# A change to a kernel

A Trainium2 kernel in Tile. Each change is traced through the code before it is run; then its result is given, and at the end why.

## The inputs

From the reference program:

~~~python
D_MODEL = 1024
BATCH = 1
SEQ = 256
DEPTH = 2
N_A_LAYERS = DEPTH // 2
N_B_LAYERS = DEPTH - N_A_LAYERS
MLSTM_HEADS = 4
MLSTM_INNER = 2 * D_MODEL
MLSTM_HEAD_DIM = MLSTM_INNER // MLSTM_HEADS
CONV_WIDTH = 4
MLSTM_CHUNK = 128
ATTN_HEADS = 16
ATTN_HEAD_DIM = D_MODEL // ATTN_HEADS
MOBA_BLOCK = 256
MOBA_TOPK = 3
MOBA_QCHUNK = 32
N_EXPERTS = 16
N_GROUPS = 4
EXPERTS_PER_GROUP = N_EXPERTS // N_GROUPS
MOE_TOPK = 2
D_FF_EXPERT = 512
MOE_ROW_BLOCK = 256
DEEPNORM_ALPHA = (2.0 * DEPTH) ** 0.25
DEEPNORM_BETA = (8.0 * DEPTH) ** -0.25
LN_EPS = 1e-5
N_MOD_PER_LAYER = 6
kernel_name = 'hybrid_mlstm_moba_groupmoe'
~~~

The reference program's inputs, by name, type and shape:

~~~text
x: float32 [1, 256, 1024]
c: float32 [1, 1024]
w_ada: float32 [1024, 14336]
b_ada: float32 [14336]
ln_g: float32 [2, 2, 1024]
ln_b: float32 [2, 2, 1024]
a_w_in: float32 [1, 1024, 4096]
a_conv_w: float32 [1, 4, 2048]
a_conv_b: float32 [1, 2048]
a_wq: float32 [1, 4, 512, 512]
a_wk: float32 [1, 4, 512, 512]
a_wv: float32 [1, 4, 512, 512]
a_w_if: float32 [1, 2048, 8]
a_b_if: float32 [1, 8]
a_gn_g: float32 [1, 2048]
a_skip: float32 [1, 2048]
a_w_out: float32 [1, 2048, 1024]
b_w_kv: float32 [1024, 2048]
b_wq: float32 [1, 1024, 1024]
b_wo: float32 [1, 1024, 1024]
moe_w_router: float32 [1024, 16]
moe_b_router: float32 [16]
moe_w_gate: float32 [2, 16, 1024, 512]
moe_w_up: float32 [2, 16, 1024, 512]
moe_w_down: float32 [2, 16, 512, 1024]
~~~

## The kernel

This version passes the check below. Parts that the changes do not touch are left out, as marked.

~~~python
from collections import deque
from contextlib import ExitStack
import numpy as np
import concourse.bass as bass
import concourse.tile as tile
from concourse import mybir
F32 = mybir.dt.float32
F32R = mybir.dt.float32r
BF16 = mybir.dt.bfloat16
I32 = mybir.dt.int32
AF = mybir.ActivationFunctionType
OP = mybir.AluOpType
AX = mybir.AxisListType
PSUM = bass.MemoryType.PSUM
P = 128
D = 1024
S = 256
NT = S // P
KD = D // P
DI = 2048
KI = DI // P
NH = 4
DH = DI // NH
AH = 16
E = 16
NG = 4
SLOTS = 64
ALPHA = (2.0 * 2) ** 0.25
EPS = 1e-5
RING = 10
RING2 = 18
EXTRA = 4
RATE = (0.25, 0.33, 0.33)
PAIRS = ((2, 5, 8), (12, 13, 46)), ((8, 11, 20),)
WA = 3
WB = 3
AHEAD = 100
FIRST = 300
QZ = 3
SMALL = 1
LATE = 2
WARM = 5, 4
PIN = True
S0 = 1
GROUPS = 3
START = dict(p=1, P=0)
SEQ = "dddpPd1xsd0dss", "dddpPd1xsd0dss", "dddpPd1xsd0dss"
FILL = 8, 4, 14
LEAD = 1, 4
PE_ORDER = 1, 0, 4, 3, 2
LAST = (0, 256), (256, 256), (512, 256), (768, 256)
PAST = 4
AT = 2, 6
BACC = dict(dynamic_dma_scratch_size=1024)
BIG = 1e30
PAD = 8, 48, 56
def _columns(groups):
    at, span, o = {}, [], 0
    for g, names in enumerate(groups):
        o0 = o
        for n, w in names:
            at[n] = (g, o - o0, w)
            o += w
        span.append((o0, o - o0))
    return at, span, o
PC, PC_SPAN, NPC = _columns(((("c", KD), ("bada", 112), ("lng", 32), ("lnb", 32), ("wr", KD * E), ("br", E)),
                             (("wif", KI * 8), ("cb", KI), ("gn", KI), ("skip", KI), ("cw", 4 * KI), ("bif", 2))))
CS, CS_SPAN, NCS = _columns(((("ident", P), ("sel4", 1), ("iota", SLOTS), ("selr", E), ("pick", 28), ("low", 1)),
                             (("hide", S), ("before", P), ("self", 12)), (("dist", 384),)))
def constants():
# ... lines 71 to 73 left out
    def put(name, v):
        g, o, w = CS[name]
        o += CS_SPAN[g][0]
        a[:, o:o + w] = v
# ... lines 78 to 88 left out
    for q in range(4):
        m[32 * q, 24 + q] = m[32 * q + 16, 24 + q] = 1
    put("pick", m)
    put("low", -((p % 32) // 16))
    m = np.zeros((P, 12))
    for g in range(4):
# ... lines 95 to 104 left out
class Ordered:
    pinned = False
    def __init__(self, tc, engine):
        self.tc, self.engine = tc, engine
    def __getattr__(self, name):
        f = getattr(self.engine, name)
        if not self.pinned:
            return f
        def g(*a, **kw):
            return self.tc.keep_in_program_order(f(*a, **kw))
        return g
class Blocks:
    def __init__(self, parts):
        self.parts = parts
    def __getitem__(self, key):
        p, k, n = key
        size = self.parts[0].shape[1]
        i, j = (k, k + 1) if isinstance(k, int) else (k.start, k.stop)
        assert (j - 1) // size == i // size
        return self.parts[i // size][p, i % size if isinstance(k, int) else slice(i % size, (j - 1) % size + 1), n]
def body(tc, **aps):
    with ExitStack() as ctx:
        _body(ctx, tc, **aps)
def _body(ctx, tc, x, w_ada, a_w_in, a_wq, a_wk, a_wv, a_w_out, b_w_kv, b_wq, b_wo, moe_w_gate, moe_w_up,
          moe_w_down, pc, rows, cst, out):
    nc = tc.nc
    V, A, T = [Ordered(tc, e) for e in (nc.vector, nc.scalar, nc.tensor)]
    G = nc.gpsimd
    keep = ctx.enter_context(tc.tile_pool(name="keep", bufs=1))
    small = ctx.enter_context(tc.tile_pool(name="small", bufs=2))
    keep.tile([P, PAD[0]], F32, name="pad")
    ctx.enter_context(tc.tile_pool(name="edge", bufs=1, side="right")).tile([P, PAD[2]], F32, name="padr")
    ring = ctx.enter_context(tc.tile_pool(name="ring", bufs=RING * 2))
    psA = ctx.enter_context(tc.tile_pool(name="psA", bufs=4, space=PSUM))
    psB = ctx.enter_context(tc.tile_pool(name="psB", bufs=4, space=PSUM))
    def bankA(name):
        return psA.tile([P, 512], F32, tag="A", name=name)
    def bankB(name):
        return psB.tile([P, 512], F32, tag="B", name=name)
    cs = {0: keep.tile([P, CS_SPAN[0][1]], F32, name="cs")}
    pk = {0: keep.tile([P, PC_SPAN[0][1]], F32, name="pk")}
    xt = keep.tile([P, NT, D], F32, name="xt")
    lnr = keep.tile([P, 512], F32R, name="lnr")
    pick = keep.tile([P, 28], F32R, name="pick")
    nc.sync.dma_start(pk[0][:, 0:KD], pc[:, 0:KD])
    def load_x(q):
        nc.sync.dma_start(xt[:, :, 256 * q:256 * q + 256], x[:, 256 * q:256 * q + 256].rearrange("(t p) d -> p t d", p=P))
    def C(name):
        g, o, w = CS[name]
        return cs[g][:, o:o + w]
    def K(name):
        g, o, w = PC[name]
        return pk[g][:, o:o + w]
    def load_group(pool, tiles, spans, src, g, queue=A):
        o, w = spans[g]
        tiles[g] = pool.tile([P, w], F32, name=f"group{len(tiles)}_{w}")
        queue.dma_start(tiles[g], src[:, o:o + w])
    ident = C("ident")
    more, plan = deque(), deque()
    work = []
    count = [0]
    def pieces(name, *srcs):
        count[0] += 1
        srcs = [src.rearrange("(k p) n -> p k n", p=P) for src in srcs]
        _, k, n = srcs[0].shape
        m = min(1024 // n, k)
        parts = [[] for _ in srcs]
        for i in range(k // m):
            for z, src in enumerate(srcs):
                pool = ring
                if plan and plan[0]:
                    pool = more[0]
                    more.rotate(-1)
                plan.rotate(-1)
                parts[z].append(pool.tile([P, m, n], F32, tag="w", name=f"{name}_{z}{i}"))
                nc.sync.dma_start(parts[z][i], src[:, m * i:m * i + m, :])
        return [Blocks(v) for v in parts]
    def piece(name, src):
        return pieces(name, src)[0]
    def more_rings(stack, n, name, side=None, lead=0):
        new = [stack.enter_context(tc.tile_pool(name=f"{name}{i}", bufs=1, side=side, reuse_waits="tile")) for i in range(n)]
        more.extendleft(new if side is None else new[::-1])
        make_plan(lead)
        def end():
            for p in new:
                more.remove(p)
            make_plan(0)
        stack.callback(end)
    def make_plan(lead):
        plan.clear()
        if more:
            n, m = 2 * RING + len(more) - lead, len(more)
            plan.extend([0] * lead + [(i + 1) * m // n - i * m // n for i in range(n)])
    def room(name, n):
        return [ring.tile([P, 1024], F32, tag="w", name=f"{name}{i}") for i in range(n)]
    def cols(w, j, name):
        v = [piece(f"{name}_{i}", w[512 * i:512 * i + 512, 512 * j:512 * j + 512]) for i in range(2)]
        return lambda k: v[k // 4][:, k % 4:k % 4 + 2, :]
    def split(pool, src, name, dst=None, low=None):
        if dst is None:
            dst = pool.tile([P, 2, 2, 512], F32R, tag="whl", name=name)
        with tc.high_priority(AHEAD):
            A.copy(dst[:, 0], src)
            (low or V).tensor_tensor(dst[:, 1], src, dst[:, 0].bitcast(F32), op=OP.subtract)
        return [(dst[:, 0, i, :], dst[:, 1, i, :]) for i in range(2)]
    def split_to(hi, lo, src):
        A.copy(hi, src)
        V.tensor_tensor(lo, src, hi.bitcast(F32), op=OP.subtract)
    def mm3(ps, l, r, start, stop):
        T.matmul(ps, l[0], r[0], start=start, stop=False, skip_group_check=True)
        T.matmul(ps, l[0], r[1], start=False, stop=False, skip_group_check=True)
        T.matmul(ps, l[1], r[0], start=False, stop=stop, skip_group_check=True)
    def block_cm(banks, w, act, start, stop):
        for c in range(4):
            o = banks[c // 2][:, 256 * (c % 2):256 * (c % 2) + 256]
            mm3(o, tuple(v[:, P * c:P * c + P] for v in w), act, start and c % 2 == 0, stop)
    def dense_cm(pool, w, ks, act, banks, name, part=None):
        for i in range(0, len(ks), 2):
            if part is not None and i not in part:
                continue
            pump()
            ws = split(pool, w(ks[i]), f"{name}{ks[i]}")
            for z in range(2):
                if z:
                    pump()
                block_cm(banks, ws[z], act(i + z), i + z == 0, i + z == len(ks) - 1)
    def dense_tm(pool, w, ks, act, banks, name):
        for i in range(0, len(ks), 2):
            pump()
            ws = split(pool, w(ks[i]), f"{name}{ks[i]}")
            for z in range(2):
                if z:
                    pump()
                for t in range(NT):
                    mm3(banks[t], act(i + z, t), ws[z], i + z == 0, i + z == len(ks) - 1)
    mod = keep.tile([P, 14, KD], F32, name="mod")
    coef = keep.tile([P, 8, KD], F32, name="coef")
    csil = K("c")
    epsc = keep.tile([P, 1], F32, name="epsc")
    warm = keep.tile([P, 1], F32, name="warm")
    wr = keep.tile([P, KD * E + E], F32, name="wr")
    rb = keep.tile([P, 2 * E], F32, name="rb")
    G.memset(wr, 0.0)
    ones = keep.tile([P, 1], F32, name="ones")
    G.memset(ones, 1.0)
    A.activation(epsc, ones, AF.Silu)
    G.memset(epsc, EPS)
    A.activation(csil, csil, AF.Silu)
    gaterow = {}
    before = keep.tile([P, P], BF16, name="before")
    onesq = keep.tile([P, 1], BF16, name="onesq")
    G.memset(onesq, 1.0)
    def stay_warm(n, name):
        if n:
            ps = bankB(f"warm{name}")
        for _ in range(n):
            tc.keep_in_program_order(T.matmul(ps, onesq.to_broadcast([P, P]), onesq.to_broadcast([P, 512]), start=True, stop=True))
    def shared(name):
        return keep.tile([P, 512], F32, tag="shared", name=name)
    def ada_load(j, k):
        return piece(f"ada{j}_{k}", w_ada[P * k:P * k + P, D * j:D * j + D])[:, 0, :]
    def ada_columns(j, n, ps):
        mr = small.tile([P, P * n], F32, tag=("cv" if n == 2 else "lntmp"), name=f"mr{j}")
        A.copy(mr, ps)
        yield 0
        yield 0
        pt = bankB(f"adat{j}")
        for b in range(n):
            T.transpose(pt[:, P * b:P * b + P], mr[:, P * b:P * b + P], ident)
        o = slice(KD * j, KD * j + 4 * n)
        V.tensor_tensor(mod.rearrange("p j k -> p (j k)")[:, o].rearrange("p (g b) -> p g b", g=4),
                        pt[:, 0:P * n].rearrange("p (b g z) -> p g b z", b=n, g=4)[:, :, :, 0],
                        K("bada")[:, o].rearrange("p (g b) -> p g b", g=4), op=OP.add)
    def ada_vector(j, delay=3):
        acc = work[0].tile([P, D], F32, tag="adacc", name=f"adacc{j}")
        for k in range(KD):
            w, c = ada_load(j, k), csil[:, k:k + 1]
            if k == 0:
                V.tensor_scalar(acc, w, c, None, op0=OP.mult)
            else:
                V.scalar_tensor_tensor(acc, w, c, acc, op0=OP.mult, op1=OP.add)
            yield 1
        for _ in range(delay):
            yield 0
        ps = bankB(f"adaps{j}")
        for g in range(4):
            T.matmul(ps[32 * g:32 * g + 32, 0:256], ones.to_broadcast([P, 32]), acc[:, 256 * g:256 * g + 256], start=True, stop=True)
        busy.clear()
        yield from ada_columns(j, 2, ps[:, 0:256])
    def ada_pair(j, i):
        ps = bankB(f"adapp{j}")
        for k in range(KD):
            w = [ada_load(v, k) for v in (j, i)]
            for g in range(4):
                T.matmul(ps[32 * g:32 * g + 32, :], csil[:, k:k + 1].to_broadcast([P, 32]), w[g // 2][:, 512 * (g % 2):512 * (g % 2) + 512],
                         start=(k == 0), stop=(k == KD - 1))
            if k % 2:
                yield 0
        if i == j + 1:
            yield from ada_columns(j, 4, ps)
        else:
            hl = keep.tile([P, 512], F32R, tag="shared", name=f"mr{j}")
            A.copy(hl, ps)
            V.scalar_tensor_tensor(hl, hl.bitcast(F32), C("low"), ps, op0=OP.mult, op1=OP.add)
            gaterow[j], gaterow[i] = (hl, 0), (hl, 2)
    todo, tail, pairs, busy = deque(), deque(), deque(), []
    rate = [1.0, 0.0]
    pumps = [0]
    def step(g):
        try:
            return next(g)
        except StopIteration:
            return None
    def pump():
        for p in list(tail):
            if step(p[1]) is None:
                tail.remove(p)
        while pairs and pairs[0][2] <= pumps[0]:
            tail.append(pairs.popleft())
        pumps[0] += 1
        rate[1] = min(rate[1] + rate[0], 2.0)
        while todo and rate[1] >= 1 and busy[:1] in ([], [todo[0][0]]):
            r = step(todo[0][1])
            if r:
                busy[:] = [todo[0][0]]
                rate[1] -= r
            else:
                tail.append(todo.popleft())
    def ada_all(js=range(14)):
        for q in (tail, todo, pairs):
            for p in [p for p in q if set(p[0]) & set(js)]:
                for _ in p[1]:
                    pass
                q.remove(p)
    def queue(js, r, ps):
        rate[0] = r
        pumps[0] = 0
        todo.extend(((j,), ada_vector(j)) for j in js)
        pairs.extend(((j, i), ada_pair(j, i), n) for j, i, n in ps)
    def gate_rows(j):
        gt = keep.tile([P, D], F32, tag="gate", name=f"gate{j}")
        hl, g = gaterow[j]
        for h in range(2):
            pg = bankB(f"adag{j}_{h}")
            for r, v in ((16 + 2 * (j // 3) + h, lnr), (24 + g + h, hl)):
                T.matmul(pg, pick[:, r:r + 1].to_broadcast([P, P]), v, start=(v is lnr), stop=(v is hl))
            A.activation(gt[:, 512 * h:512 * h + 512], pg, AF.Identity, bias=ones)
        return gt
    def coefs(i, ln, jsh, ks=slice(0, KD)):
        sc = coef[:, 2 * i, :]
        sh = coef[:, 2 * i + 1, :]
        V.tensor_scalar(sc[:, ks], mod[:, jsh + 1, ks], 1.0, None, op0=OP.add)
        if ln is None:
            V.tensor_copy(sh[:, ks], mod[:, jsh, ks])
        else:
            V.tensor_tensor(sh, sc, K("lnb")[:, 8 * ln:8 * ln + 8], op=OP.mult)
            V.tensor_tensor(sh, sh, mod[:, jsh, :], op=OP.add)
            V.tensor_tensor(sc, sc, K("lng")[:, 8 * ln:8 * ln + 8], op=OP.mult)
        return sc, sh
    def before_moe(layer):
# ... lines 365 to 369 left out
        t = small.tile([P, 2, KD, E], F32, tag="cv", name=f"wrt{layer}")
        for z, m in enumerate((sc, sh)):
            V.tensor_tensor(t[:, z], wk, m.unsqueeze(2).to_broadcast([P, KD, E]), op=OP.mult)
        ps = bankB(f"rb{layer}")
        T.matmul(ps[:, 0:2 * KD * E], ones.to_broadcast([P, P]), t.rearrange("p z k e -> p (z k e)"), start=True, stop=True)
        V.tensor_reduce(rb.rearrange("p (z e) -> p z e", z=2), ps[:, 0:2 * KD * E].rearrange("p (z k e) -> p z e k", z=2, k=KD),
                        axis=AX.X, op=OP.add)
        V.scalar_tensor_tensor(wr[:, 0:KD * E].rearrange("p (k e) -> p k e", e=E), rb[:, 0:E].unsqueeze(1).to_broadcast([P, KD, E]),
                               -1.0 / D, t[:, 0], op0=OP.mult, op1=OP.add)
        return gate
    def ln_rows(ln, t, scale):
        for q in range(2):
            for h in range(2):
                A.activation(t[q][:, 512 * h:512 * h + 512], ln_bank(ln, q, h, bankB), AF.Copy, scale=scale)
        return t
    def ln_bank(ln, q, h, bank):
        pg = bank(f"lnps{ln}_{q}_{h}")
        r = 8 * q + 2 * ln + h
        T.matmul(pg, pick[:, r:r + 1].to_broadcast([P, P]), lnr, start=True, stop=True)
        return pg
    def transposed(src, name, k2):
        pt = bankB(f"{name}{k2}")
        for kk in range(2):
            k = 2 * k2 + kk
            for t in range(NT):
                T.transpose(pt[:, 256 * kk + P * t:256 * kk + P * t + P], src[:, t, P * k:P * k + P], ident)
        return pt
    def modulated(src, emit, name):
        for k2 in range(KD // 2):
            pt = transposed(src, name, k2)
            for kk in range(2):
                emit(2 * k2 + kk, pt[:, 256 * kk:256 * kk + 256], k2 % 2)
    def affine(dst, ps, sc, sh, k, odd):
        if odd:
            V.tensor_scalar(dst, ps, sc[:, k:k + 1], sh[:, k:k + 1], op0=OP.mult, op1=OP.add)
        else:
            A.activation(dst, ps, AF.Identity, bias=sh[:, k:k + 1], scale=sc[:, k:k + 1])
    def affine_split(hi, lo, sc, sh, nm):
        def emit(k, ps, odd):
            t = small.tile([P, S], F32, tag="cv", name=f"{nm}{k}")
            affine(t, ps, sc, sh, k, odd)
            split_to(hi[:, k, :], lo[:, k, :], t)
        return emit
    def preload(func):
        ins = A.activation(warm, epsc, func)
        tc.keep_in_program_order(ins)
        return ins.ins
    def rstd_of(dst, var):
        A.activation(dst, var, AF.Sqrt, bias=epsc)
        V.reciprocal(dst, dst)
    def add_gated(t, o, n, y, gate, name, dst=xt):
        c = slice(o, o + n)
        tmp = small.tile([P, 512], F32, tag="lntmp", name=f"lntmp{name}{t}{o}")[:, 0:n]
        V.tensor_tensor(tmp, y, gate[:, c], op=OP.mult)
        V.tensor_tensor(dst[:, t, c], dst[:, t, c], tmp, op=OP.add)
    def ln_stats(src, t, name):
        st = small.tile([P, 4, 6], F32, tag="lnst", name=f"lnst{name}{t}")
        mv = small.tile([P, 2], F32, tag="lnmv", name=f"lnmv{name}{t}")
        rs = small.tile([P, 1], F32, tag="lnrs", name=f"lnrs{name}{t}")
        for i in range(4):
            V.bn_stats(st[:, i, :], src[:, t, 256 * i:256 * i + 256])
        V.bn_aggr(mv, st)
        rstd_of(rs, mv[:, 1:2])
        return mv[:, 0:1], rs
    def normalise(src, t, st, on_act=False):
        if on_act:
            nb = small.tile([P, 1], F32, tag="lnnb", name=f"lnnb{count[0]}_{t}")
            V.scalar_tensor_tensor(nb, st[0], -1.0, st[1], op0=OP.mult, op1=OP.mult)
            return A.activation(xt[:, t, :], src[:, t, :], AF.Identity, bias=nb, scale=st[1])
        return V.tensor_scalar(xt[:, t, :], src[:, t, :], st[0], st[1], op0=OP.subtract, op1=OP.mult)
    def ln_affine(h):
        c = slice(512 * h, 512 * h + 512)
        pg, pb_ = [ln_bank(1, q, h, bankB) for q in range(2)]
        for t in range(NT):
            V.scalar_tensor_tensor(xt[:, t, c], xt[:, t, c], ALPHA, pg, op0=OP.mult, op1=OP.mult)
            V.scalar_tensor_tensor(xt[:, t, c], pb_, ALPHA, xt[:, t, c], op0=OP.mult, op1=OP.add)
    actx = ExitStack()
    wsp = actx.enter_context(tc.tile_pool(name="wsp", bufs=WA))
    work.append(actx.enter_context(tc.tile_pool(name="worka", bufs=1)))
    pa = actx.enter_context(tc.tile_pool(name="pa", bufs=1))
    pe = actx.enter_context(tc.tile_pool(name="pe", bufs=1))
    ph = pe.tile([P, KD, S], F32R, tag="hh", name="hh")
    xc, vall = {}, {}
    for n in PE_ORDER:
        if n == 4:
            pl_ = pe.tile([P, KD, S], F32R, name="hl")
        else:
            xc[n] = pe.tile([P, 4, S], F32, tag=f"xc{n}", name=f"xc{n}")
            vall[n] = pe.tile([P, NT, DH], F32, tag=f"v{n}", name=f"v{n}")
    ptx = ExitStack()
    pt1 = ptx.enter_context(tc.tile_pool(name="pt", bufs=1, side="right"))
    sT = pe.tile([P, NH, 384], F32, name="sT")
# ... lines 462 to 466 left out
    def start_ada_load(q):
        for m in (1, 0):
            wada[m, q] = piece(f"ada{m}_{q}", w_ada[:, D * m + 256 * q:D * m + 256 * q + 256])
            if m and q == 0:
                nc.sync.dma_start(cs[0][:, 0:P + 1], cst[:, 0:P + 1])
                load_x(0)
                nc.sync.dma_start(pk[0][:, KD:], pc[:, KD:PC_SPAN[0][1]])
            elif m:
                load_x(q)
    def start_sum(q, m):
        w = wada[m, q]
        ps = bankB(f"adas{m}_{q}")
        acc = [pa.tile([P, 256], F32, tag="kq"[m], name=f"adacs{m}_{q}")]
# ... lines 480 to 488 left out
    def start_mod(q, m):
        acc, red = sums[m, q]
        pt = bankB(f"adat{m}_{q}")
        with tc.high_priority(FIRST):
            for b in range(2):
                for i, a in enumerate(acc):
                    T.matmul(pt[:, b:b + 1], a[:, P * b:P * b + P], red, start=(i == 0), stop=(i == len(acc) - 1))
            k = slice(2 * q, 2 * q + 2)
            if m:
                V.scalar_tensor_tensor(sc[:, k], pt[:, 0:2], 1.0, K("bada")[:, KD + 2 * q:KD + 2 * q + 2], op0=OP.add, op1=OP.add)
            else:
                V.tensor_tensor(sh[:, k], pt[:, 0:2], K("bada")[:, k], op=OP.add)
    def start_x(q):
        x_ = small.tile([P, 2, S], F32, tag="lntmp", name=f"xT0_{q}")
        A.copy(x_, transposed(xt, "tx", q).rearrange("p (k s) -> p k s", k=2))
        return x_
    def start_emit(q, x_):
        with tc.high_priority(FIRST):
            t = [small.tile([P, S], F32, tag="cv", name=f"aff0_{q}_{kk}") for kk in range(2)]
            for kk in range(2):
                k = 2 * q + kk
                affine(ph[:, k, :], x_[:, kk, :], sc, sh, k, 0)
                affine(t[kk], x_[:, kk, :], sc, sh, k, 1)
            for kk in range(2):
                k = 2 * q + kk
                V.tensor_tensor(pl_[:, k, :], t[kk], ph[:, k, :].bitcast(F32), op=OP.subtract)
    def start_split(q):
        h = sum(z == q for z, _ in halves)
        halves[q, h] = split(wsp, win[h, 2 * q], f"win{h}_{2 * q}")
# ... lines 518 to 530 left out
            G.tensor_copy(pick, C("pick"))
            G.tensor_copy(before, C("before"))
    def start_dense(q, hs=range(3)):
        for h in hs:
            ws = halves[q, h] if (q, h) in halves else split(wsp, win[h, 2 * q], f"win{h}_{2 * q}")
            for z in range(2):
                k = 2 * q + z
                block_cm(banks[h], ws[z], hact(k), k == 0, k == KD - 1)
                yield
# ... lines 540 to 552 left out
    for _ in range(3 - S0):
# ... lines 554 to 571 left out
        for _ in dense:
# ... lines 573 to 576 left out
    def xm_part(h, banks=None):
        if banks is None:
            banks = [bankA(f"xm{h}_{i}") for i in range(2)]
            dense_cm(wsp, cols(a_w_in, h, f"win{h}"), range(KD), hact, banks, f"win{h}_")
        xm = pt1.tile([P, 4, 3 + S], F32, tag="xm", name=f"xm{h}")
        G.memset(xm[:, :, 0:3], 0.0)
        for i in range(2):
            A.copy(xm[:, 2 * i:2 * i + 2, 3:3 + S], banks[i].rearrange("p (a b) -> p a b", a=2))
        mh = pt1.tile([P, 4, S], F32R, tag="mh", name=f"mh{h}")
        ml = pt1.tile([P, 4, S], F32R, tag="ml", name=f"ml{h}")
        split_to(mh, ml, xm[:, :, 3:3 + S])
        cw = K("cw").rearrange("p (j k) -> p j k", j=4)
        cv = pa.tile([P, 4, S], F32, tag="q", name=f"cv{h}")
        for j in range(4):
            for c in range(4):
                n = 4 * h + c
                if j == 0:
                    A.activation(cv[:, c, :], xm[:, c, 0:S], AF.Identity, bias=K("cb")[:, n:n + 1], scale=cw[:, 0, n:n + 1])
                else:
                    V.scalar_tensor_tensor(cv[:, c, :], xm[:, c, j:j + S], cw[:, j, n:n + 1], cv[:, c, :], op0=OP.mult, op1=OP.add)
        A.activation(xc[h], cv, AF.Silu)
        ch = pa.tile([P, 4, S], F32R, tag="ch", name=f"ch{h}")
        cl = pt1.tile([P, 4, S], F32R, tag="cl", name=f"cl{h}")
        split_to(ch, cl, xc[h])
        return mh, ml, ch, cl
    def qkv_part(h, parts):
        mh, ml, ch, cl = parts
        wv, wq, wk = [(lambda v: lambda k: v[:, k:k + 2, :])(piece(f"w{n}{h}", w[h])) for n, w in (("v", a_wv), ("q", a_wq), ("k", a_wk))]
        banks = [bankA(f"v{h}_{t}") for t in range(NT)]
        dense_tm(wsp, wv, range(4), lambda k, t: (mh[:, k, P * t:P * t + P], ml[:, k, P * t:P * t + P]), banks, f"wv{h}_")
        for t in range(NT):
            A.copy(vall[h][:, t, :], banks[t])
        qT = pa.tile([P, 4, S], F32, tag="q", name=f"qT{h}")
        kT = pa.tile([P, 4, S], F32, tag="k", name=f"kT{h}")
        for nm, w, dst in (("q", wq, qT), ("k", wk, kT)):
            banks = [bankA(f"{nm}{h}_{i}") for i in range(2)]
            dense_cm(wsp, w, range(4), lambda k: (ch[:, k, :], cl[:, k, :]), banks, f"w{nm}{h}_")
            for i in range(2):
                pv = banks[i].rearrange("p (a b) -> p a b", a=2)
                A.copy(dst[:, 2 * i:2 * i + 2, :], pv)
        ps = bankB(f"sps{h}")
        for k in range(4):
            T.matmul(ps[:, 0:S], kT[:, k, 0:P], qT[:, k, :], start=(k == 0), stop=(k == 3))
        for k in range(4):
            T.matmul(ps[:, S:384], kT[:, k, P:S], qT[:, k, P:S], start=(k == 0), stop=(k == 3))
        A.activation(sT[:, h, :], ps[:, 0:384], AF.Copy, scale=DH ** -0.5)
    def gates_part():
# ... lines 624 to 627 left out
        sif = pa.tile([P, S], F32, name="sif")
# ... lines 629 to 632 left out
        r1 = [small.tile([NH, 2, S], F32, tag="lntmp", name=f"grow{i}") for i in range(2)]
        gi, gf, ge, gu = [r1[i // 2][:, i % 2, :] for i in range(4)]
        gl, gd = [small.tile([NH, S], F32, tag="cv", name=f"growa{i}") for i in range(2)]
# ... lines 636 to 641 left out
        V.tensor_scalar(gu, ge, 1.0, None, op0=OP.add)
        A.activation(gl, gu, AF.Ln)
        V.tensor_scalar(gd, gu, -1.0, None, op0=OP.add)
        V.tensor_tensor(gd, ge, gd, op=OP.subtract)
        V.reciprocal(gu, gu)
        V.tensor_tensor(gd, gd, gu, op=OP.mult)
        V.tensor_tensor(gl, gl, gd, op=OP.add)
        V.scalar_tensor_tensor(gf, gf, 0.0, gl, op0=OP.min, op1=OP.subtract)
        G.memset(gz, 0.0)
        V.tensor_tensor_scan(gb, gf, gz, 0.0, op0=OP.add, op1=OP.add)
        V.tensor_tensor(gg, gi, gb, op=OP.subtract)
        gM = pa.tile([P, S], F32, name="gM")
# ... lines 654 to 656 left out
        A.activation(gm, gm, AF.Exp, scale=-1.0)
# ... lines 658 to 661 left out
        gcol = pa.tile([P, NT, 8], F32, name="gcol")
        V.tensor_copy(gcol, pcol[:, 0:16].rearrange("p (t j) -> p t j", t=2))
        return gM, gcol
    def decay_part(h, gM, gcol):
        hide = C("hide")
        pm = bankB(f"pm{h}")
        T.matmul(pm[:, 0:S], ident[:, h:h + 1].to_broadcast([P, P]), gM, start=True, stop=True)
        arg = small.tile([P, 384], F32, tag="lntmp", name=f"arg{h}")
        V.scalar_tensor_tensor(arg[:, 0:S], pm[:, 0:S], gcol[:, 0, h:h + 1], hide, op0=OP.subtract, op1=OP.max)
        V.scalar_tensor_tensor(arg[:, S:384], pm[:, P:S], gcol[:, 1, h:h + 1], hide[:, 0:P], op0=OP.subtract, op1=OP.max)
        A.activation(arg, arg, AF.Exp, scale=-1.0)
        V.tensor_tensor(sT[:, h, :], sT[:, h, :], arg, op=OP.mult)
    for _ in start_dense(3, range(1)):
        pass
    parts = xm_part(0, banks[0])
    for _ in start_dense(3, range(1, 3)):
        pass
    queue((3, 4, 6, 7), RATE[0], PAIRS[0])
    for h in range(1, NH):
        nxt = xm_part(h, banks[h] if h < 3 else None)
        qkv_part(h - 1, parts)
        parts = nxt
# ... lines 684 to 688 left out
    def z_dense(h, part):
        if h not in zs:
            zs[h] = cols(a_w_in, 4 + h, f"wz{h}"), [(bankA if h < 2 else bankB)(f"z{h}_{i}") for i in range(2)]
        dense_cm(wsp, zs[h][0], range(KD), hact, zs[h][1], f"wz{h}_", part)
    def z_out(h):
        sz = pa.tile([P, 4, S], F32, tag=("q", "k")[h % 2], name=f"sz{h}")
        for i in range(2):
            A.activation(sz[:, 2 * i:2 * i + 2, :], zs[h][1][i].rearrange("p (a b) -> p a b", a=2), AF.Silu)
        return sz
    def z_part(h):
        z_dense(h, range(KD))
        return z_out(h)
    rate[0] = RATE[1]
    sz = {0: z_part(0)}
    for h in range(NH):
        decay_part(h, gM, gcol)
    pd = bankB("pd")
    for h in range(NH):
        T.matmul(pd[32 * h:32 * h + 32, 0:S], ones.to_broadcast([P, 32]), sT[:, h, 0:S], start=True, stop=False)
        T.matmul(pd[32 * h:32 * h + 32, P:S], ones.to_broadcast([P, 32]), sT[:, h, S:384], start=False, stop=True)
    dr = small.tile([P, S], F32, tag="cv", name="denrow")
    A.copy(dr, pd[:, 0:S])
    pdt = bankB("pdt")
    for t in range(NT):
        T.transpose(pdt[:, P * t:P * t + P], dr[:, P * t:P * t + P], ident)
    den = pa.tile([P, NT, NH], F32, name="den")
    pdv = pdt[:, 0:S].rearrange("p (t h z) -> p t h z", t=NT, h=NH)[:, :, :, 0]
    V.scalar_tensor_tensor(den, pdv, -1.0, gcol[:, :, 4:8], op0=OP.mult, op1=OP.max)
    V.tensor_tensor(den, den, pdv, op=OP.max)
    V.reciprocal(den, den)
    den2 = pa.tile([P, NT, NH], F32, name="den2")
    V.tensor_tensor(den2, den, den, op=OP.mult)
    def num_part(h):
        nums = []
        for t in range(NT):
            pn = bankB(f"num{h}_{t}")
            src = [(0, sT[:, h, P * t:P * t + P])] + ([(1, sT[:, h, S:384])] if t else [])
            for i, (s_, l) in enumerate(src):
                T.matmul(pn, l, vall[h][:, s_, :], start=(i == 0), stop=(i == len(src) - 1))
            nums.append(pn)
        mv = small.tile([P, NT, 2], F32, tag="gnmv", name=f"gnmv{h}")
        for t in range(NT):
            st = small.tile([P, 6], F32, tag="gnst", name=f"gnst{h}_{t}")
            V.bn_stats(st, nums[t])
            V.bn_aggr(mv[:, t, :], st)
        sg = small.tile([P, NT], F32, tag="sg", name=f"sg{h}")
# ... lines 735 to 737 left out
        hn = pa.tile([P, NT, DH], F32, tag="ch", name=f"hn{h}")
        nb = small.tile([P, NT], F32, tag="gnnb", name=f"gnnb{h}")
# ... lines 740 to 743 left out
    def act_part(h, hn):
        hl = []
        def room_for():
            for n in ("v", "xc"):
                hl.append(pe.tile([P, 4, S], F32R, tag=f"{n}{h % 2}", name=f"a{n}{h}"))
        def split_half(c2):
            c = slice(2 * c2, 2 * c2 + 2)
            split_to(hl[0][:, c, :], hl[1][:, c, :], sz[h][:, c, :])
        if h >= 2:
            room_for()
        for c2 in range(2):
# ... lines 755 to 759 left out
            for c in range(2):
                n = 4 * h + 2 * c2 + c
                u = small.tile([P, S], F32, tag="cv", name=f"u{n}")
# ... lines 763 to 767 left out
        if h < 2:
            room_for()
            for c2 in range(2):
                split_half(c2)
        ah, al = hl
        return ah, al
    def wout_load(h):
        return [piece(f"wout{h}_{hf}", a_w_out[512 * h:512 * h + 512, 512 * hf:512 * hf + 512]) for hf in range(2)]
    def wout_part(h, w, ahl):
        ws = {}
        late = pe.tile([P, 2, 2, 512], F32R, tag="hh", name="wlate") if h == 3 else None
# ... lines 779 to 808 left out
    def moe(layer, y, gate1, last):
        ln0 = 2 * layer
        jm = 6 * layer + 3
        with ExitStack() as mc:
            pm = mc.enter_context(tc.tile_pool(name=f"pm{layer}", bufs=1, reuse_waits="tile"))
            p2 = mc.enter_context(tc.tile_pool(name=f"pmd{layer}", bufs=2, reuse_waits="tile"))
            pm.tile([P, PAD[1]], F32, name=f"pad{layer}")
# ... lines 816 to 818 left out
            xT = pm.tile([P, NT, KD, P], F32, tag="xe", name=f"xT{layer}")
            xh = pm.tile([P, NT, D], F32R, name=f"xh{layer}")
            xl = pm.tile([P, NT, D], F32R, name=f"xl{layer}")
            lg = pm.tile([P, NT, E], F32, name=f"lg{layer}")
            for t in range(NT):
# ... lines 824 to 834 left out
                lr = small.tile([P, P], F32, tag="cv", name=f"lr{layer}_{t}")
# ... lines 836 to 842 left out
            def split_x(t):
                with tc.issue_after(end):
                    A.copy(xh[:, t, :], xt[:, t, :])
            def low_part(t):
                for h in range(2):
                    c = slice(512 * h, 512 * h + 512)
                    V.tensor_tensor(xl[:, t, c], xt[:, t, c], xh[:, t, c].bitcast(F32), op=OP.subtract)
            split_x(0)
            def sm(nm, shape, dt=F32):
                return pm.tile([P] + shape, dt, name=f"{nm}_{layer}")
            def bc(t, n):
                return t.unsqueeze(len(t.shape)).to_broadcast(list(t.shape) + [n])
# ... lines 855 to 867 left out
            def losses(dst, s):
                for d, ge, lt in ((1, 0, 1), (2, 2, 2), (3, 1, 0)):
                    V.tensor_tensor(dst[:, :, d:4, ge], s[:, :, 0:4 - d], s[:, :, d:4], op=OP.is_ge)
                    V.tensor_tensor(dst[:, :, 0:4 - d, lt], s[:, :, 0:4 - d], s[:, :, d:4], op=OP.is_lt)
# ... lines 872 to 899 left out
            W = sm("W", [NT, E])
# ... lines 901 to 906 left out
            def onehot(q):
                oh = ohs[q] = pm.tile([P, NT, 4, SLOTS], F32R, tag="oh", name=f"onehot{layer}_{q}")
                for t in range(NT):
                    ins = V.tensor_tensor(oh[:, t], bc(pos[:, t, 4 * q:4 * q + 4], SLOTS),
                                          C("iota").unsqueeze(1).to_broadcast([P, 4, SLOTS]), op=OP.is_equal)
                return ins.ins
# ... lines 913 to 929 left out
            def slots(t, e, n):
                return ohs[e // 4][:, t, e % 4:e % 4 + n, :].rearrange("p e s -> p (e s)")
            def gather(q):
                xe = pm.tile([P, KD, 256], F32, tag="xe", name=f"xe{layer}_{q}")
                def product(ps, k2, kk, t, v, **kw):
                    k = 2 * k2 + kk
                    T.matmul(ps[:, 256 * kk:256 * kk + 256], v[:, t, P * k:P * k + P], slots(t, 4 * q, 4), **kw)
                def out(k2, ps):
                    for kk in range(2):
                        k = 2 * k2 + kk
                        affine(xe[:, k, :], ps[:, 256 * kk:256 * kk + 256], sc, sh, k, k2 % 2)
# ... lines 941 to 956 left out
            def slots_T(b):
                pt = bankA(f"oT{layer}_{b}")
                for t in range(NT):
                    T.matmul(pt[:, 160 * t:160 * t + 160], slots(t, 2 * b, 2), wide[:, t, :], start=True, stop=True)
                pv = pt[:, 0:320].rearrange("p (t c) -> p t c", t=NT)
                ohT[b] = p2.tile([P, S], F32R, tag="ohT", name=f"ohT{layer}_{b}")
                V.tensor_copy(ohT[b].rearrange("p (t s) -> p t s", t=NT), pv[:, :, 0:P])
                for z in range(2):
                    r = slice(64 * z, 64 * z + 64)
                    V.tensor_reduce(wsl[r, b:b + 1], pv[r, :, P:].rearrange("p t (v e) -> p e t v", v=2)[:, 2 * b + z], axis=AX.XY, op=OP.add)
            def chunks(b):
                return ((0, 512), (512, 512)) if b < E // 2 - SMALL else LAST
# ... lines 969 to 975 left out
            def load(b, part, ahead=0):
                n = max(i for i, (c, p, _) in enumerate(order) if (c, p) == (b, part)) + 1 + ahead
                for c, p, i in order[len(ws):n]:
                    if p < 2:
                        src = [(moe_w_gate, moe_w_up)[p][layer, 2 * c + z, 512 * i:512 * i + 512, :] for z in range(2)]
                    else:
                        o, w = chunks(c)[i]
                        src = [moe_w_down[layer, 2 * c + z, :, o:o + w] for z in range(2)]
                    ws[c, p, i] = pieces(f"w{layer}_{c}_{p}{i}", *src)
            def gate_up(b, xe, p, name, between=None, bank=bankA):
                ps = bank(f"{name}{layer}_{b}")
                for k in range(KD):
                    if between and k == KD // 2:
                        between()
                    for z in range(2):
                        T.matmul(ps[64 * z:64 * z + 64, :], xe[:, k, P * (b % 2) + 64 * z:P * (b % 2) + 64 * z + 64],
                                 ws[b, p, k // 4][z][:, k % 4, :], start=(k == 0), stop=(k == KD - 1))
                return ps
            def gated(b, pg):
                a = shared(f"a{layer}_{b}")
                A.activation(a, pg, AF.Silu)
                return a
            def up_part(b, xe, a, between=None):
                pu = gate_up(b, xe, 1, "pu", between)
                V.tensor_tensor(a, a, pu, op=OP.mult)
            def transposed_a(b, a, tag="aT"):
                pt = bankB(f"aT{layer}_{b}")
                for k in range(4):
                    T.transpose(pt[:, P * k:P * k + P], a[:, P * k:P * k + P], ident)
                aT = pm.tile([P, 4, P], F32, tag=tag, name=f"aT{layer}_{b}")
                A.copy(aT, pt.rearrange("p (k s) -> p k s", k=4))
                return aT
            def down(b, h, py, aT):
                for k in range(4):
                    for z in range(2):
                        T.matmul(py[64 * z:64 * z + 64, :], aT[:, k, 64 * z:64 * z + 64], ws[b, 2, h][z][:, k, :],
                                 start=(k == 0), stop=(k == 3))
            def combine(b, h, y):
                o, w = chunks(b)[h]
                for t in range(NT):
                    po = bankB(f"po{layer}_{b}_{t}{h}")[:, 0:w]
                    oh = ohT[b][:, P * t:P * t + P]
                    if b == last_b:
                        T.matmul(po, oh.bitcast(F32), y, start=True, stop=True)
                        V.tensor_tensor(acc[:, t, o:o + w], acc[:, t, o:o + w], po, op=OP.add)
                    else:
                        for i in range(2):
                            T.matmul(po, oh, y[i], start=i == 0, stop=i == 1)
                        add_gated(t, o, w, po, gate, f"e{layer}_{b}_", acc)
            def outputs(b, h, py):
                o, w = chunks(b)[h]
                if b == last_b:
                    if not yg:
                        yg.append(pm.tile([P, D], F32, tag="xe", name=f"yg{layer}"))
                    y = yg[0][:, o:o + w]
                    V.scalar_tensor_tensor(y, py, wsl[:, b:b + 1], gate[:, o:o + w], op0=OP.mult, op1=OP.mult)
                    return y
                yh, yl = [pm.tile([P, w], F32R, tag=f"{n}{h % 2}", name=f"{n}{layer}_{b}_{h}") for n in ("yh", "yl")]
                A.activation(yh, py, AF.Copy, scale=wsl[:, b:b + 1])
                V.scalar_tensor_tensor(yl, py, wsl[:, b:b + 1], yh.bitcast(F32), op0=OP.mult, op1=OP.subtract)
                return yh, yl
            yg = []
            held = []
            def combine_held():
                for h in held:
                    combine(*h)
                held.clear()
            def down_part(*pairs, hold=False):
                for b, aT in pairs:
                    for h, (o, w) in enumerate(chunks(b)):
                        py = bankA(f"py{layer}_{b}_{h}")[:, 0:w]
                        down(b, h, py, aT)
                        if not hold:
                            combine_held()
                        held.append((b, h, outputs(b, h, py)))
                if not hold:
                    combine_held()
            def overflow():
                with tc.tile_pool(name=f"ov{layer}", bufs=1) as po_:
# ... lines 1055 to 1058 left out
                    def next_w():
                        turn[0] += 1
                        return wts[turn[0] % 4]
                    for t in range(NT):
                        for h in range(2):
                            pt = bankB(f"oxT{layer}_{t}{h}")
                            xs = small.tile([P, 512], F32, tag="lntmp", name=f"ox{layer}_{t}{h}")
# ... lines 1066 to 1071 left out
                    cnt = po_.tile([P, 1], F32, name=f"ocnt{layer}")
                    V.memset(cnt, 0.0)
                    with tc.For_i(0, E, 1) as e:
                        sel = po_.tile([P, E], F32, name=f"osel{layer}")
                        wc = po_.tile([P, NT], F32, name=f"owc{layer}")
                        V.tensor_scalar(sel, C("iota")[:, 0:E], cnt, None, op0=OP.is_equal)
                        V.tensor_scalar(cnt, cnt, 1.0, None, op0=OP.add)
                        for t in range(NT):
                            s2 = po_.tile([P, E], F32, name=f"os2{layer}_{t}")
                            V.tensor_tensor(s2, W2[:, t, :], sel, op=OP.mult)
                            V.tensor_reduce(wc[:, t:t + 1], s2, axis=AX.X, op=OP.add)
                        for t in range(NT):
# ... lines 1084 to 1098 left out
                            for h in range(2):
# ... lines 1100 to 1106 left out
                                tmp = small.tile([P, 512], F32, tag="lntmp", name=f"oy{layer}_{t}{h}")
# ... lines 1108 to 1123 left out
            def rest():
                n = nc.values_load(mxi[0:1, 0:1], min_val=0, max_val=S)
                with tc.If(n > SLOTS):
                    overflow()
# ... lines 1128 to 1131 left out
                def middle():
                    combine_held()
                    slots_T(b + 1)
# ... lines 1135 to 1159 left out
            for t in range(NT):
                st = ln_stats(acc, t, f"n{layer}")
                if last:
                    for h in range(2):
# ... lines 1164 to 1166 left out
                        nc.sync.dma_start(out[P * t:P * t + P, c], acc[:, t, c])
                else:
                    end = normalise(acc, t, st)
        return None if last else end
    end = moe(0, yA, gate, False)
    ptx.close()
    bctx = ExitStack()
    wsp = bctx.enter_context(tc.tile_pool(name="wspb", bufs=WB, reuse_waits="tile"))
    pbh = bctx.enter_context(tc.tile_pool(name="pbh", bufs=1, reuse_waits="tile"))
    pb3 = bctx.enter_context(tc.tile_pool(name="pb3", bufs=3, reuse_waits="tile"))
    work[0] = bctx.enter_context(tc.tile_pool(name="workb", bufs=1, reuse_waits="tile"))
    pb2 = bctx.enter_context(tc.tile_pool(name="pb2", bufs=2, reuse_waits="tile"))
    pb = bctx.enter_context(tc.tile_pool(name="pb", bufs=1, reuse_waits="tile"))
    ptq = ctx.enter_context(ExitStack())
    pq = ptq.enter_context(tc.tile_pool(name="pq", bufs=1, side="right"))
    qh = pq.tile([P, KD, S], F32R, name="qh")
    ql = pq.tile([P, KD, S], F32R, name="ql")
    kh = pb.tile([P, KD, S], F32R, name="kh")
    kl = pb.tile([P, KD, S], F32R, name="kl")
# ... lines 1186 to 1188 left out
    kT = pbh.tile([P, KD, S], F32, tag="kT", name="bkT")
    vv = pbh.tile([P, NT, D], F32, tag="vv", name="bv")
    qs = [pb.tile([P, 2, S], F32, name=f"qs{i}") for i in range(QZ)]
    load_group(pb, cs, CS_SPAN, cst, 2)
    dist = C("dist")
    def k_part(i):
        w = cols(b_w_kv, i, f"wk_{i}")
        banks = [bankA(f"bk{i}_{c}") for c in range(2)]
        dense_cm(wsp, w, range(KD), lambda k: (kh[:, k, :], kl[:, k, :]), banks, f"bk{i}_")
        for c in range(2):
            A.copy(kT[:, 4 * i + 2 * c:4 * i + 2 * c + 2, :], banks[c].rearrange("p (a b) -> p a b", a=2))
    def v_part(i):
        w = cols(b_w_kv, 2 + i, f"wv_{i}")
        banks = [bankA(f"bv{i}_{t}") for t in range(NT)]
        dense_tm(wsp, w, range(KD), lambda k, t: (kh[:, k, P * t:P * t + P], kl[:, k, P * t:P * t + P]), banks, f"bv{i}_")
        for t in range(NT):
            A.copy(vv[:, t, 512 * i:512 * i + 512], banks[t])
    def q_part(i):
        w = cols(b_wq, i, f"wq_{i}")
        banks = [bankA(f"bq{i}_{c}") for c in range(2)]
        dense_cm(wsp, w, range(KD), lambda k: (qh[:, k, :], ql[:, k, :]), banks, f"bq{i}_")
        for c2 in range(2):
            V.tensor_scalar(qs[(2 * i + c2) % QZ], banks[c2].rearrange("p (a b) -> p a b", a=2), 0.125, None, op0=OP.mult)
    def scores(e):
        q = qs[(e // 2) % QZ]
        sb = pb3.tile([P, 2, 384], F32, tag="sb", name=f"sb{e}")
        ps = [bankB(f"s{2 * e + par}") for par in range(2)]
# ... lines 1216 to 1222 left out
        mx = small.tile([P, NT, 2], F32, tag="mx", name=f"mx{e}")
        sm_ = small.tile([P, NT, 2], F32, tag="smx", name=f"smx{e}")
# ... lines 1225 to 1230 left out
        for t, par, c in parts:
            if t:
                A.activation(sb[:, par, c], sb[:, par, c], AF.Copy, scale=sm_[:, t, par:par + 1])
            else:
                V.tensor_scalar(sb[:, par, c], sb[:, par, c], sm_[:, t, par:par + 1], None, op0=OP.mult)
        return sb
    def attend(e, sb, bank=bankA):
        po = bank(f"bo{e}")
        pT = []
        for par in range(2):
# ... lines 1241 to 1244 left out
            pT.append(pb2.tile([P, 384], F32, tag="pT", name=f"bpT{h}"))
            A.copy(pT[par], pt[:, 0:384])
        for t in range(NT):
            for par in range(2):
                h = 2 * e + par
                T.matmul(po[64 * par:64 * par + 64, P * t:S], vv[:, t, 64 * h:64 * h + 64], pT[par][:, S * t:S + P * t],
                         start=(t == 0), stop=(t == NT - 1))
        A.copy(oh_[:, e, :], po[:, 0:S])
        V.tensor_tensor(ol_[:, e, :], po[:, 0:S], oh_[:, e, :].bitcast(F32), op=OP.subtract)
    with tc.issue_after(end.ins):
        queue((9, 10), RATE[2], PAIRS[1])
        k_part(0)
    modulated(xt, affine_split(qh, ql, scq, shq, "affq"), "tq")
    oh_ = pbh.tile([P, KD, S], F32R, tag="oh", name="oh_")
    ol_ = pbh.tile([P, KD, S], F32R, name="ol_")
# ... lines 1260 to 1287 left out
    def wo_mm(t, hf, k, wp):
        mm3(yB[t][hf], (oh_[:, k, P * t:P * t + P], ol_[:, k, P * t:P * t + P]), wp, k == 0, k == KD - 1)
# ... lines 1290 to 1300 left out
    late = [pbh.tile([P, 2, 2, 512], F32R, tag=n, name=f"{n}_wo") for n in ("kT", "vv")]
    for hf in range(2):
        for k in range(4, KD, 2):
            pump()
            pump()
            wps[k, hf], wps[k + 1, hf] = split(wsp, w[hf](k), f"bo{hf}_{k}", None if hf else late[(k - 4) // 2])
    gate = before_moe(1)
    ada_all()
# ... lines 1309 to 1314 left out
_BIG = ['x', 'w_ada', 'a_w_in', 'a_wq', 'a_wk', 'a_wv', 'a_w_out', 'b_w_kv', 'b_wq', 'b_wo', 'moe_w_gate', 'moe_w_up',
        'moe_w_down']
_OUT = (S, D)
# ... lines 1318 to 1334 left out
def kernel(**inputs):
    import concourse.bacc as _bacc
    from concourse.bass_utils import run_bass_kernel_spmd as _run
    arr = lay_out(inputs)
    nc = _bacc.Bacc("TRN2", target_bir_lowering=False, num_devices=1, **BACC)
    feeds, args = {}, {}
    for n, a in arr.items():
        feeds[f"in_{n}_dram"] = a
        args[n] = nc.dram_tensor(f"in_{n}_dram", a.shape, mybir.dt.from_np(a.dtype), kind="ExternalInput").ap()
    args["out"] = nc.dram_tensor("out_0_dram", _OUT, F32, kind="ExternalOutput").ap()
# ... lines 1345 to 1349 left out
~~~

## The check

Each version is built for the chip and then run in the instruction-level simulator with its race detector on. The run must end, and the outputs must be finite and agree with the reference within bounds. A version can fail by a data race, a semaphore race, a deadlock, NaN or inf, wrong values, a read of memory that it has not written, or a refusal by the build. The simulator fills memory that was never written with NaN and refuses most reads of bytes that still belong to an earlier tile. Tile gives a tile its slot at its first write; tiles of one tag take their slots in the order in which the code first writes them, while other ready work may be reordered; a deadlock over slots is found when the kernel is built.

## Change 1, to the kernel above

~~~diff
--- before.py
+++ after.py
@@ -30,8 +30,8 @@
 RING = 10
 RING2 = 18
 EXTRA = 4
-RATE = (0.25, 0.33, 0.33)
-PAIRS = ((2, 5, 8), (12, 13, 46)), ((8, 11, 20),)
+RATE = (0.45, 0.35, 0.55)
+PAIRS = ((2, 5, 44),), ()
 WA = 3
 WB = 3
 AHEAD = 100
@@ -250,7 +250,7 @@
     A.activation(epsc, ones, AF.Silu)
     G.memset(epsc, EPS)
     A.activation(csil, csil, AF.Silu)
-    gaterow = {}
+    gaterow, gates = {}, []
     before = keep.tile([P, P], BF16, name="before")
     onesq = keep.tile([P, 1], BF16, name="onesq")
     G.memset(onesq, 1.0)
@@ -264,10 +264,10 @@
     def ada_load(j, k):
         return piece(f"ada{j}_{k}", w_ada[P * k:P * k + P, D * j:D * j + D])[:, 0, :]
     def ada_columns(j, n, ps):
-        mr = small.tile([P, P * n], F32, tag=("cv" if n == 2 else "lntmp"), name=f"mr{j}")
+        mr = work[0].tile([P, P * n], F32, tag="mr", name=f"mr{j}")
         A.copy(mr, ps)
-        yield 0
-        yield 0
+        for _ in range(6):
+            yield 0
         pt = bankB(f"adat{j}")
         for b in range(n):
             T.transpose(pt[:, P * b:P * b + P], mr[:, P * b:P * b + P], ident)
@@ -290,7 +290,18 @@
         for g in range(4):
             T.matmul(ps[32 * g:32 * g + 32, 0:256], ones.to_broadcast([P, 32]), acc[:, 256 * g:256 * g + 256], start=True, stop=True)
         busy.clear()
-        yield from ada_columns(j, 2, ps[:, 0:256])
+        if is_gate(j):
+            if j % 2 == 0:
+                gates.append(keep.tile([P, 512], F32R, tag="shared", name=f"mr{j}"))
+            gate_parts(j, gates[-1][:, 256 * (j % 2):256 * (j % 2) + 256], ps[:, 0:256], range(4))
+        else:
+            yield from ada_columns(j, 2, ps[:, 0:256])
+    def is_gate(j):
+        return j < 12 and j % 3 == 2
+    def gate_parts(j, hl, ps, groups):
+        A.copy(hl, ps)
+        V.scalar_tensor_tensor(hl, hl.bitcast(F32), C("low"), ps, op0=OP.mult, op1=OP.add)
+        gaterow[j] = hl, groups
     def ada_pair(j, i):
         ps = bankB(f"adapp{j}")
         for k in range(KD):
@@ -303,10 +314,8 @@
         if i == j + 1:
             yield from ada_columns(j, 4, ps)
         else:
-            hl = keep.tile([P, 512], F32R, tag="shared", name=f"mr{j}")
-            A.copy(hl, ps)
-            V.scalar_tensor_tensor(hl, hl.bitcast(F32), C("low"), ps, op0=OP.mult, op1=OP.add)
-            gaterow[j], gaterow[i] = (hl, 0), (hl, 2)
+            gate_parts(j, keep.tile([P, 512], F32R, tag="shared", name=f"mr{j}"), ps, (0, 1))
+            gaterow[i] = gaterow[j][0], (2, 3)
     todo, tail, pairs, busy = deque(), deque(), deque(), []
     rate = [1.0, 0.0]
     pumps = [0]
@@ -343,11 +352,16 @@
         pairs.extend(((j, i), ada_pair(j, i), n) for j, i, n in ps)
     def gate_rows(j):
         gt = keep.tile([P, D], F32, tag="gate", name=f"gate{j}")
-        hl, g = gaterow[j]
+        hl, groups = gaterow[j]
+        n = len(groups) // 2
         for h in range(2):
             pg = bankB(f"adag{j}_{h}")
-            for r, v in ((16 + 2 * (j // 3) + h, lnr), (24 + g + h, hl)):
-                T.matmul(pg, pick[:, r:r + 1].to_broadcast([P, P]), v, start=(v is lnr), stop=(v is hl))
+            r = 16 + 2 * (j // 3) + h
+            T.matmul(pg, pick[:, r:r + 1].to_broadcast([P, P]), lnr, start=True, stop=False, skip_group_check=True)
+            for i in range(n):
+                r = 24 + groups[n * h + i]
+                T.matmul(pg[:, 512 // n * i:512 // n * i + 512 // n], pick[:, r:r + 1].to_broadcast([P, P]), hl, start=False, stop=(i == n - 1),
+                         skip_group_check=True)
             A.activation(gt[:, 512 * h:512 * h + 512], pg, AF.Identity, bias=ones)
         return gt
     def coefs(i, ln, jsh, ks=slice(0, KD)):
@@ -676,7 +690,7 @@
     parts = xm_part(0, banks[0])
     for _ in start_dense(3, range(1, 3)):
         pass
-    queue((3, 4, 6, 7), RATE[0], PAIRS[0])
+    queue((3, 4, 12, 13, 6, 7), RATE[0], PAIRS[0])
     for h in range(1, NH):
         nxt = xm_part(h, banks[h] if h < 3 else None)
         qkv_part(h - 1, parts)
@@ -1252,7 +1266,7 @@
         A.copy(oh_[:, e, :], po[:, 0:S])
         V.tensor_tensor(ol_[:, e, :], po[:, 0:S], oh_[:, e, :].bitcast(F32), op=OP.subtract)
     with tc.issue_after(end.ins):
-        queue((9, 10), RATE[2], PAIRS[1])
+        queue((8, 9, 10, 11), RATE[2], PAIRS[1])
         k_part(0)
     modulated(xt, affine_split(qh, ql, scq, shq, "affq"), "tq")
     oh_ = pbh.tile([P, KD, S], F32R, tag="oh", name="oh_")
~~~

### Trace

1. Hunks in order.
- Constants: `RATE` becomes 0.45, 0.35, 0.55; `PAIRS` keeps only (2, 5), now at pump 44.
- `gates = []` is added.
- `ada_columns`: `mr` moves from `small` tags "cv"/"lntmp" to `work[0]` tag "mr" (bufs 1), with six yields instead of two.
- `ada_vector`: gate indices write halves of a "shared" tile through the new `is_gate` and `gate_parts`.
- `ada_pair`: uses `gate_parts`; `gaterow` now holds tuples of groups.
- `gate_rows`: one `lnr` matmul, then n accumulating matmuls over column slices.
- First `queue` gains 12 and 13; the second gains 8 and 11.

2. Pair layout. `ada_pair(2, 5)` fills partitions 32g..32g+31 with `w[g // 2]`, half `g % 2`. So groups 0, 1 are the halves of j=2, and 2, 3 those of j=5. `gate_parts(j, ..., ps, (0, 1))` sets `gaterow[2]`; the next line sets `gaterow[5]` with (2, 3). In `gate_rows`, n = 2 // 2 = 1; h=0 gives r = 24 + groups[0], h=1 gives 24 + groups[1], slice 0:512. For j=5 these are rows 26 and 27. The old code used 24 + g + h with g = 0 or 2: the same rows.

3. Vector layout. For j=8 the matmul puts columns 256g..256g+255 at partitions 32g, in `ps[:, 0:256]`. 8 % 3 == 2 and 8 % 2 == 0, so a tile is appended and half 0:256 is written. For j=11, odd, the half 256:512 of `gates[-1]` is written. The queue order is 8, 9, 10, 11, so the append comes first. In `gate_rows`, n = 4 // 2 = 2: h=0 uses groups 0 and 1 at slices 0:256 and 256:512; h=1 uses 2 and 3. The gate columns 512h + 256i are group 2h + i. Correct.

4. High and low parts. `put("low", -((p % 32) // 16))` is 0 on the lower sixteen partitions and -1 on the upper. `gate_parts` makes hl = hl*low + ps: the high value below, where 0*hl + ps is rounded to F32R on output, and the remainder above. `pick` column 24+q has ones at 32q and 32q+16, so high and low are summed. All 128 partitions of `ps` are written by four 32-wide outputs before the reads. The ScalarE and VectorE operands are SBUF and PSUM, with one PSUM tensor per VectorE instruction. Legal.

5. Does the split accumulation drop bits? The `lnr` matmul with `start=True` covers all 512 columns and all partitions. The Trainium skill's PSUM page says that such a first matmul clears the bank's written-bits and sets those of its outputs; later ones without it add. The two 256-column matmuls have `start=False`, so each adds once. For n=1 one 512-column matmul adds. Moving operand `hl` is 256 wide for n=2 and 512 for n=1, equal to the output width. TensorE matmuls complete in program order by the tensor-engine page. The bank is read only afterwards by `A.activation`, ordered by Tile. Closed.

6. The "shared" slot, one buffer. Its tiles in order: mr2, a0_*, mr8, a1_*. mr2 starts at pump 44. Pumps after the first `queue`: h=1 gives 12, h=2 gives 24, h=3 gives 32 after `xm_part` and 44 after `qkv_part(2)`. The next pump admits the pair; four yields, then its end at about pump 49, during the last head, well ahead of `wout_part`. mr8 is written in the attention phase, after moe 0 has used every a0. j=11 writes the second half of a tile already live. a1 follows `before_moe(1)`. No cycle, provided gate 11 is read before a1, as the sequence shows.

7. The "mr" slot, one buffer. Could a second mr be written before the first one's transposes are issued? `busy` is cleared before the columns part, so the next vector may begin then. It needs eight units; at 0.55 a pump, with credit at most 2.0, at least ten pumps pass, plus three delay yields. The six yields end first. In a flush, `ada_all` takes `tail` before `todo`, finishing the older one. A flush by a subset `js` could be different, but its calls before moe 0 are left out. From the printed lines, closed.

8. Is every gate made before its read? 8, 9, 10, 11 are 32 units, at 0.55 about 58 pumps, plus blocking while `busy` waits. The k, v and q parts give 8+8+16+16 = 48 pumps, the last wo loop 8, with further ones in unprinted lines. `gate = before_moe(1)` stands before the bare `ada_all()`. If 11 is late, `gaterow[11]` would fail at build, unless a flush comes before its read; lines 365 to 369 are left out. The old code had 9 and 10 with the same need, for `mod`. The rate fits the pump count roughly. Not closed firmly, and no failure follows.

9. Vectors 12 and 13. Each writes mod columns 8j..8j+7: 256g + 128b matches `(g b)`. 48 units in the first queue: 56 pumps at 0.45 give 25, then 32 z pumps at 0.35 give 11, and the rest falls to wout pumps or a flush, in left-out lines. Leftover vectors 6 and 7 had the same fate before; the new 12 and 13 precede them.

10. Space, phase A, bytes per partition: keep 20608, padr 224, ring 81920, small about 6912, wsp 24576, adacc 4096, pa about 14464, pe 55296, pt 16448. Sum 224544. The second `pc` and `cst` groups, if live here, add about 2592: 227136. The new mr is 1024 (n=2; n=4 never occurs): 228160. With 229376 active and the 1024 scratch of `BACC` removed, at most 228352 remain. It fits by less than 192 on the printed tiles. Unprinted tiles in lines 462 to 466 or 624 to 641 could pass this; the total cannot be closed.

11. Space, phase B: 109664 common, wspb 24576, pbh 32768, pb3 9216, workb 4096, pb2 3072, pb 24064, pq 16384: 223840; with mr 224864, under the limit by about 3,300. Closed on the printed lines.

12. Weighing. The arithmetic, the bits and both single-slot orders hold. The riskiest new access is the 256-column accumulation onto the `lnr` bank, closed by `start=True, stop=False` over the whole bank before `start=False`. What remains are phase A's narrow space and the timing of `gaterow[11]`, both resting on unprinted lines. A pass is forecast, with a build refusal as the chief alternative.

Verdict before the run: it passes the check (chance of passing: 66 in 100).

### Result

The version passed the check. It also gave the right result on a Trainium2 chip.

## Why change 1 passed

A near version deadlocked:

~~~text
DeadlockException: Deadlock detected!
Tile growa1_1613 (needed by I-1620, InstTensorScalarPtr from kernel.py::658) is waiting for a slot of tag 'cv' of pool 'small' (bufs=2); all of that tag's slots are held by growa0_1612, mr4_1540.
Tile adacc13_2016 (needed by I-2019, InstTensorScalarPtr from kernel.py::283) is waiting for a slot of tag 'adacc' of pool 'worka' (bufs=1); all of that tag's slots are held by adacc12_1542.
Tile sz0_2050 (needed by I-2051, InstActivation from kernel.py::710) is waiting for a slot of tag 'q' of pool 'pa' (bufs=1); all of that tag's slots are held by qT3_1742.
[cut]
~~~

From that version to this one:

~~~diff
--- before.py
+++ after.py
@@ -265,5 +265,5 @@
         return piece(f"ada{j}_{k}", w_ada[P * k:P * k + P, D * j:D * j + D])[:, 0, :]
     def ada_columns(j, n, ps):
-        mr = small.tile([P, P * n], F32, tag=("cv" if n == 2 else "lntmp"), name=f"mr{j}")
+        mr = work[0].tile([P, P * n], F32, tag="mr", name=f"mr{j}")
         A.copy(mr, ps)
         for _ in range(6):
~~~

The place most likely to break is the life of `mr`. `ada_columns` now leaves six pumps between `A.copy(mr, ps)` and the transposes that read it, so other code is emitted in between. In the near version `mr` still took tag "cv" of `small` (two buffers). `gates_part` takes two more tiles of that tag, `growa0` and `growa1`, with no pump visible between them.

The message shows it: `growa1_1613` waits while `growa0_1612` and `mr4_1540` hold both slots. `gl` and `gd` are needed together (`V.tensor_tensor(gl, gl, gd, op=OP.add)`), so only `mr4` could give way, and its transposes are likely emitted after the gate code. The waits of `adacc13` and `sz0` are likely consequences; the message is cut.

The line `mr = work[0].tile([P, P * n], F32, tag="mr", name=f"mr{j}")` takes `mr` out of that tag, so only another `mr` can compete. The next needs eight paid steps, more than the six yields last.

The earlier kernel shared "cv" but yielded only twice and at another rate; that likely kept the transposes ahead of the gate code. The rule is the stated Tile one: slots go at first write, in code order within a tag.

The trace in hindsight. The forecast was right. 

Step 7 decided most: it showed that one "mr" cannot overlap the next. The trace did not ask why `mr` left tag "cv", so the near deadlock went unseen, and step 12 ranked the 256-column accumulation as riskiest instead.

The recount agrees: 44 pumps after the loop, at least 48 + 8 pumps in phase B, 32 units at 0.55 needing about 58, 228160 bytes in phase A and about 3,300 spare in phase B.

The result settles the doubts on phase A space and on `gaterow[11]` being set in time. Steps 7, 8, 9 and 10 rested partly on left-out lines.

To carry over. When a change lengthens the pump delay between a tile's write and its last read, list every other tile of that tag emitted in the gap and compare with `bufs`. A separate tag removes that contention if its own successive tiles cannot overlap.
